# A change to a kernel

A Trainium2 kernel in Tile. Each change is traced through the code before it is run; then its result is given, and at the end why.

## The reference

~~~python
import math
import jax, jax.numpy as jnp
from jax import lax
import numpy as np
D_MODEL = 1024
BATCH = 1
SEQ = 1024
DEPTH = 1
CHUNK = 64
MIX_WIDTH = D_MODEL
RET_WIDTH = MIX_WIDTH // 2
CONV_WIDTH_CH = MIX_WIDTH - RET_WIDTH
RET_HEADS = 4
RET_HEAD_DIM = RET_WIDTH // RET_HEADS
CONV_GROUPS = 4
CONV_K = 3
D_FF = 2816
ROPE_BASE = 10000.0
N_IN_COLS = 4 * RET_WIDTH + 3 * CONV_WIDTH_CH
N_ADA = 6
EPS = 1e-6
kernel_name = 'hybrid_retention_shortconv_convffn_adaln'
def rms_norm(x, g):
    xf = x.astype(jnp.float32)
    y = xf * lax.rsqrt(jnp.mean(xf * xf, axis=-1, keepdims=True) + EPS)
    return (y * g.astype(jnp.float32)).astype(x.dtype)
def modulate(h, shift, scale):
    return h * (1.0 + scale[:, None, :]) + shift[:, None, :]
def causal_dwconv(x, w, b):
    ch = x.shape[-1]
    y = lax.conv_general_dilated(
        x, w[:, None, :].astype(x.dtype), window_strides=(1,),
        padding=[(CONV_K - 1, 0)], dimension_numbers=('NWC', 'WIO', 'NWC'),
        feature_group_count=ch)
    return y + b.astype(x.dtype)
def rotary(x, positions):
    dh = x.shape[-1]
    inv_freq = ROPE_BASE ** (-jnp.arange(0, dh, 2, dtype=jnp.float32) / dh)
    ang = positions.astype(jnp.float32)[..., None] * inv_freq
    cos = jnp.cos(ang)[:, :, None, :].astype(x.dtype)
    sin = jnp.sin(ang)[:, :, None, :].astype(x.dtype)
    x1, x2 = jnp.split(x, 2, axis=-1)
    return jnp.concatenate([x1 * cos - x2 * sin, x2 * cos + x1 * sin], axis=-1)
def chunk_retention(q, k, v, log_gamma):
    b, s, h, dk = q.shape
    dv = v.shape[-1]
    n = s // CHUNK
    q = q.reshape(b, n, CHUNK, h, dk).astype(jnp.float32) * (dk ** -0.5)
    k = k.reshape(b, n, CHUNK, h, dk).astype(jnp.float32)
    v = v.reshape(b, n, CHUNK, h, dv).astype(jnp.float32)
    j = jnp.arange(CHUNK, dtype=jnp.float32)
    intra_decay = jnp.exp(jnp.abs(j[:, None] - j[None, :])[None] * log_gamma[:, None, None])
    scores = jnp.einsum('bnihd,bnjhd->bnhij', q, k) * intra_decay
    intra = jnp.einsum('bnhij,bnjhv->bnihv', scores, v)
    k_w = jnp.exp((CHUNK - 1 - j)[:, None] * log_gamma[None, :])
    kv = jnp.einsum('bnjhd,jh,bnjhv->nbhdv', k, k_w, v)
    chunk_decay = jnp.exp(CHUNK * log_gamma)[None, :, None, None]
    def step(state, kv_n):
        return state * chunk_decay + kv_n, state
    _, prev = lax.scan(step, jnp.zeros((b, h, dk, dv), jnp.float32), kv)
    q_w = jnp.exp((j + 1.0)[:, None] * log_gamma[None, :])
    cross = jnp.einsum('bnihd,ih,nbhdv->bnihv', q, q_w, prev)
    return (intra + cross).reshape(b, s, h, dv)
def setup_inputs(seed: int = 0) -> dict:
    key = jax.random.key(seed)
    ks = jax.random.split(key, 20)
    f32 = jnp.float32
    nrm = lambda k, shape, scale: jax.random.normal(k, shape, f32) * scale
    x = jax.random.normal(ks[0], (BATCH, SEQ, D_MODEL), f32)
    c = jax.random.normal(ks[1], (BATCH, D_MODEL), f32)
    positions = jnp.broadcast_to(jnp.arange(SEQ, dtype=jnp.int32)[None, :], (BATCH, SEQ))
    return {
        'x': x,
        'c': c,
        'positions': positions,
        'w_ada': nrm(ks[2], (D_MODEL, N_ADA * D_MODEL), D_MODEL ** -0.5),
        'b_ada': nrm(ks[3], (N_ADA * D_MODEL,), 0.02),
        'norm1_g': 1.0 + nrm(ks[4], (D_MODEL,), 0.02),
        'w_in': nrm(ks[5], (D_MODEL, N_IN_COLS), D_MODEL ** -0.5),
        'conv_mix_w': nrm(ks[6], (CONV_K, CONV_WIDTH_CH), CONV_K ** -0.5),
        'conv_mix_b': nrm(ks[7], (CONV_WIDTH_CH,), 0.02),
        'ret_norm_g': 1.0 + nrm(ks[8], (RET_WIDTH,), 0.02),
        'conv_norm_g': 1.0 + nrm(ks[9], (CONV_WIDTH_CH,), 0.02),
        'w_out': nrm(ks[10], (MIX_WIDTH, D_MODEL), MIX_WIDTH ** -0.5),
        'norm2_g': 1.0 + nrm(ks[11], (D_MODEL,), 0.02),
        'w_up': nrm(ks[12], (D_MODEL, 2 * D_FF), D_MODEL ** -0.5),
        'conv_ffn_w': nrm(ks[13], (CONV_K, 2 * D_FF), CONV_K ** -0.5),
        'conv_ffn_b': nrm(ks[14], (2 * D_FF,), 0.02),
        'w_down': nrm(ks[15], (D_FF, D_MODEL), D_FF ** -0.5),
        'final_g': 1.0 + nrm(ks[16], (D_MODEL,), 0.02),
    }
def reference(x, c, positions, w_ada, b_ada, norm1_g, w_in, conv_mix_w, conv_mix_b,
              ret_norm_g, conv_norm_g, w_out, norm2_g, w_up, conv_ffn_w, conv_ffn_b,
              w_down, final_g):
    b, s, _ = x.shape
    log_gamma = jnp.log(1.0 - 2.0 ** (-5.0 - jnp.arange(RET_HEADS, dtype=jnp.float32)))
    for _layer in range(DEPTH):
        mod = jax.nn.silu(c) @ w_ada + b_ada
        sh1, sc1, gt1, sh2, sc2, gt2 = jnp.split(mod, N_ADA, axis=-1)
        h = modulate(rms_norm(x, norm1_g), sh1, sc1)
        proj = h @ w_in
        q, k, v, g, hc, gb, gc = jnp.split(proj, 7, axis=-1)
        q = rotary(q.reshape(b, s, RET_HEADS, RET_HEAD_DIM), positions)
        k = rotary(k.reshape(b, s, RET_HEADS, RET_HEAD_DIM), positions)
        v = v.reshape(b, s, RET_HEADS, RET_HEAD_DIM)
        o = chunk_retention(q, k, v, log_gamma)
        mu = jnp.mean(o, axis=-1, keepdims=True)
        var = jnp.mean(jnp.square(o - mu), axis=-1, keepdims=True)
        o = ((o - mu) * lax.rsqrt(var + EPS)).reshape(b, s, RET_WIDTH)
        ret_out = jax.nn.silu(g) * (o * ret_norm_g).astype(x.dtype)
        conv_y = gb * causal_dwconv(gc * hc, conv_mix_w, conv_mix_b)
        conv_out = rms_norm(conv_y, conv_norm_g)
        mixed = jnp.concatenate([ret_out, conv_out], axis=-1) @ w_out
        x = x + gt1[:, None, :] * mixed
        h = modulate(rms_norm(x, norm2_g), sh2, sc2)
        u = causal_dwconv(h @ w_up, conv_ffn_w, conv_ffn_b)
        ua, ub = jnp.split(u, 2, axis=-1)
        x = x + gt2[:, None, :] * ((jax.nn.silu(ua) * ub) @ w_down)
    return rms_norm(x, final_g)
_drawn_inputs = setup_inputs
def setup_inputs(seed=0):
    import zlib
    import numpy as np
    out = dict(_drawn_inputs(seed))
    spreads = {}
    factors = {'norm1_g': 3.384,
     'conv_mix_b': 64.0,
     'ret_norm_g': 44.594,
     'conv_norm_g': 54.29,
     'norm2_g': 12.014,
     'conv_ffn_b': 28.556,
     'final_g': 24.271}
    for name, (base, spread) in spreads.items():
        noise = np.random.default_rng([zlib.crc32(name.encode()), seed]).standard_normal(out[name].shape)
        drawn = base * np.exp(spread * noise) if base else spread * noise
        out[name] = __import__('jax').numpy.asarray(drawn.astype(out[name].dtype))
    for name, factor in factors.items():
        out[name] = (out[name] * factor).astype(out[name].dtype)
    return out
~~~

## The kernel

This version passes the check below. Parts that the changes do not touch are left out, as marked.

~~~python
import math
from contextlib import ExitStack
import numpy as np
import concourse.bass as bass
import concourse.tile as tile
from concourse import mybir
from concourse._compat import with_exitstack
F32 = mybir.dt.float32
F32R = mybir.dt.float32r
I32 = mybir.dt.int32
AF = mybir.ActivationFunctionType
ALU = mybir.AluOpType
PSUM = bass.MemoryType.PSUM
P = 128
T = 1024
D = 1024
KT = D // P
TB = T // P
H = 4
DFF = 2816
NF = DFF // P
EPS = 1e-6
PI_IN = 3.1415925
TWO_PI = 2.0 * math.pi
MAGIC_1 = 1.5 * 2.0**23
MAGIC_4096 = 1.5 * 2.0**35
C1 = 6.25
C2 = 68.0 / 2048.0
C3 = -75.0 / 2.0**22
C4 = 68.0 / 2.0**30
C5 = TWO_PI - C1 - C2 - C3 - C4
def consts():
# ... lines 33 to 37 left out
    sc = P ** -0.5
    mask = np.exp(dist[:, None, :] * lg[None, :, None]) * sc * seen[:, None, :]
# ... lines 40 to 44 left out
    small = np.concatenate([np.eye(P), kw, inv_freq], axis=1).astype(np.float32)
    return np.ascontiguousarray(big), np.ascontiguousarray(small), [float(g) for g in gam]
CONST_BIG, CONST_SMALL, GAMMA = consts()
@with_exitstack
def layer(ctx: ExitStack, tc: tile.TileContext, a: dict, out: bass.AP):
# ... lines 50 to 52 left out
    cst = ctx.enter_context(tc.tile_pool(name="cst", bufs=1))
    wts = ctx.enter_context(tc.tile_pool(name="wts", bufs=1))
    wk = ctx.enter_context(tc.tile_pool(name="wk", bufs=1))
    slab = ctx.enter_context(tc.tile_pool(name="slab", bufs=1))
    def w4(name):
        return wk.tile([P, T], F32, tag="w4", name=name, bufs=6)
    def mul_add(o, i0, s, i1):
        nc.vector.scalar_tensor_tensor(out=o, in0=i0, scalar=s, in1=i1, op0=ALU.mult, op1=ALU.add)
    def raw_tile(name):
        return wts.tile([P, 8, P], F32, tag="wr", name=name, bufs=3)
    def flat(t):
        return t.rearrange("p a b -> p (a b)")
    def split(raw, name, fold=None):
        src = flat(raw)
        if fold is not None:
            nc.gpsimd.tensor_tensor(out=src, in0=src, in1=fold, op=ALU.mult)
        hi = wts.tile([P, 1024], F32R, tag="wh", name=f"{name}_h", bufs=4)
        lo = wts.tile([P, 1024], F32R, tag="wl", name=f"{name}_l", bufs=4)
        nc.scalar.copy(hi, src)
        nc.vector.tensor_tensor(out=lo, in0=src, in1=hi.bitcast(F32), op=ALU.subtract)
        return hi, lo
    def mm3(ps, st, mv, start, stop):
        nc.tensor.matmul(ps, st[0], mv[0], start=start, stop=False)
# ... lines 76 to 87 stand in the diff
    nc.vector.memset(ones, 1.0)
    nhalf = cst.tile([P, 8], F32, name="nhalf")
    nc.vector.memset(nhalf, -0.5)
    halfpi = cst.tile([P, 1], F32, name="halfpi")
    nc.vector.memset(halfpi, math.pi / 2)
    def rows(dst, src):
        nc.sync.dma_start(dst, src.rearrange("(r q) -> r q", q=P))
    psA = tc.tile_pool(name="psA", bufs=1, space=PSUM)
# ... lines 96 to 105 stand in the diff
    def rstd_of(ss, n, name, w=1):
        r = cst.tile([P, w], F32, tag=f"rstd{w}", name=name, bufs=6)
        nc.gpsimd.tensor_scalar(out=r, in0=ss, scalar1=1.0 / n, scalar2=EPS, op0=ALU.mult, op1=ALU.add)
        nc.gpsimd.tensor_tensor(out=r, in0=r, in1=nhalf[:, :w], op=ALU.pow)
        return r
    def sumsq(src, junk, name):
# ... lines 112 to 160 stand in the diff
    def ada_acc(acc, w, k0, kn):
        for k in range(kn):
            s = scol[:, k0 + k : k0 + k + 1]
            if k0 + k == 0:
                nc.vector.tensor_scalar(out=acc, in0=w[:, k], scalar1=s, scalar2=None, op0=ALU.mult)
# ... lines 166 to 176 stand in the diff
        nc.sync.dma_start(raw.rearrange("p (k c) b -> p k (c b)", k=2), src.rearrange("(k p) c -> p k c", p=P))
        hi, lo = split(raw, name)
        return hi.rearrange("p (k c) -> p k c", k=2), lo.rearrange("p (k c) -> p k c", k=2)
    def tok_major(pieces, kp, ps, tb):
        for kk in range(2):
            k = 2 * kp + kk
# ... lines 183 to 214 stand in the diff
    for kp in range(4):
        for j in range(2):
# ... lines 217 to 266 stand in the diff
        t2 = t[:, 512:1024].rearrange("p (h w d) -> p h w d", h=H, w=2)
        c1 = cos[:, tb].unsqueeze(1).to_broadcast([P, 2 * H, 64])
        s1 = sin[:, tb].unsqueeze(1).to_broadcast([P, H, 64])
        p4 = ps.rearrange("p (h w d) -> p h w d", h=H, w=2)
        d4 = dst.rearrange("p (h w d) -> p h w d", h=H, w=2)
        nc.vector.tensor_tensor(
            out=t[:, 0:512].rearrange("p (h d) -> p h d", d=64), in0=ps.rearrange("p (h d) -> p h d", d=64), in1=c1, op=ALU.mult
        )
        nc.vector.tensor_tensor(out=t2[:, :, 0], in0=p4[:, :, 1], in1=s1, op=ALU.mult)
        nc.vector.tensor_tensor(out=t2[:, :, 1], in0=p4[:, :, 0], in1=s1, op=ALU.mult)
        nc.gpsimd.tensor_tensor(out=d4[:, :, 0], in0=t1[:, :, 0], in1=t2[:, :, 0], op=ALU.subtract)
        nc.gpsimd.tensor_tensor(out=d4[:, :, 1], in0=t1[:, :, 1], in1=t2[:, :, 1], op=ALU.add)
    gt1 = cst.tile([P, D], F32, tag="row", name="gt1", bufs=2)
    gt2 = cst.tile([P, D], F32, tag="row", name="gt2", bufs=2)
    m2 = cst.tile([P, 16], F32, name="m2")
    def ada_group(ps_of):
        for dst, c0 in ((gt1, 2048), (gt2, 5120)):
            nc.sync.dma_start(dst, a["b_ada"][c0 : c0 + D].partition_broadcast(P))
        for what, c0 in (("g1", 2048), ("sc", 4096), ("sh", 3072), ("g2", 5120)):
            for hf in range(2):
                c = c0 + hf * 512
                acc = cst.tile([P, 512], F32, tag="acc", name=f"acc_{what}_{hf}", bufs=2)
# ... lines 289 to 295 left out
                ps = ps_of(f"pada_{what}_{hf}")
                if what[0] == "g":
                    dst = (gt1 if what == "g1" else gt2)[:, hf * 512 : (hf + 1) * 512]
                    nc.tensor.matmul(ps[:, 0:512], ones, acc, start=True, stop=True)
                    nc.vector.tensor_tensor(out=dst, in0=ps[:, 0:512], in1=dst, op=ALU.add)
                else:
                    for j in range(4):
                        nc.tensor.matmul(ps[:, j : j + 1], acc[:, j * P : (j + 1) * P], ones[:, 0:1], start=True, stop=True)
                    b = ba[:, c // P : c // P + 4]
                    o = 0 if what == "sc" else 8
                    dst = m2[:, o + 4 * hf : o + 4 * hf + 4]
                    nc.vector.tensor_tensor(out=dst, in0=ps[:, 0:4], in1=b, op=ALU.add)
                    if what == "sc":
                        g = g2c[:, 4 * hf : 4 * hf + 4]
                        nc.vector.scalar_tensor_tensor(out=dst, in0=dst, scalar=1.0, in1=g, op0=ALU.add, op1=ALU.mult)
                yield
    ps_ada = [mA]
    ada = ada_group(lambda n: ps_ada[0](n))
    def ada_step(n):
        for _ in range(n):
            next(ada, None)
# ... lines 317 to 323 stand in the diff
            for j in range(4):
                tok_major(kp_, kp, ps2[j // 2][:, (j % 2) * 512 : (j % 2 + 1) * 512], hf * 4 + j)
# ... lines 326 to 345 stand in the diff
        for kp in range(4):
            for j in range(4):
                tok_major(qp_, kp, ps2[j // 2][:, (j % 2) * 512 : (j % 2 + 1) * 512], hf * 4 + j)
        for j in range(4):
            tb = hf * 4 + j
            rotary(q[j], ps2[j // 2][:, (j % 2) * 512 : (j % 2 + 1) * 512], tb, f"rq_{tb}")
        return q
    oT = []
    state = [None]
    def ret_block(blk, qb):
        hs = lambda h: slice(h * P, (h + 1) * P)
        kb = k_[:, blk]
        vb = v[:, blk]
        pk = rB(f"pkT_{blk}")
        for h in range(H):
            nc.tensor.transpose(pk[:, hs(h)], kb[:, hs(h)], ident)
# ... lines 362 to 376 left out
        prev = state[0]
# ... lines 378 to 414 left out
        for h in range(H):
            nc.scalar.activation(oT[h][:, blk * P : (blk + 1) * P], pT[:, hs(h)], AF.Copy, scale=rng[:, h : h + 1])
    def w_col_piece(w, c0, name, fold=None):
        raw = raw_tile(name)
        nc.sync.dma_start(raw, w[:, c0 : c0 + P].rearrange("(k p) c -> p k c", p=P))
        hi, lo = split(raw, name)
        return hi.rearrange("p (k c) -> p k c", k=KT), lo.rearrange("p (k c) -> p k c", k=KT)
    def feat_major(w, ps, mv_of, hfs=(0, 1)):
        for hf in hfs:
            for k in range(KT):
                mm3(ps[:, hf * 512 : (hf + 1) * 512], (w[0][:, k], w[1][:, k]), mv_of(k, hf), k == 0, k == KT - 1)
    def h1(k, hf):
        s = slice(hf * 512, (hf + 1) * 512)
        return hh[:, k, s], hl[:, k, s]
    q0 = q_half(0)
    for h in range(H):
# ... lines 431 to 445 stand in the diff
    def mix_put(kt, src):
        for hf in range(2):
            s = src[:, hf * 512 : (hf + 1) * 512]
            hi = mixes[hf][:, 0, kt]
            nc.scalar.copy(hi, s)
            nc.vector.tensor_tensor(out=mixes[hf][:, 1, kt], in0=s, in1=hi.bitcast(F32), op=ALU.subtract)
    sgs = [g_proj(h) for h in range(2)]
    ret_pool.__exit__(None, None, None)
    mix_pool = tc.tile_pool(name="mix_pool", bufs=1)
    mp = mix_pool.__enter__()
    mixes[0] = slab.tile([P, 2, KT, 512], F32R, tag="S2", name="mix0")
    mixes[1] = mp.tile([P, 2, KT, 512], F32R, name="mix1")
    for h in range(H):
        sg = sgs[h] if h < 2 else g_proj(h)
# ... lines 460 to 472 stand in the diff
        nc.scalar.activation(dst, src, AF.Identity, scale=w2, bias=b)
        mul_add(dst[:, 1:T], src[:, 0 : T - 1], w1, dst[:, 1:T])
        mul_add(dst[:, 2:T], src[:, 0 : T - 2], w0, dst[:, 2:T])
    for f in range(4):
# ... lines 477 to 485 stand in the diff
                nc.scalar.copy(t, ps)
            elif nm == "hc":
                nc.vector.tensor_tensor(out=t, in0=t, in1=ps, op=ALU.mult)
                y = w4(f"y_{f}")
                conv3(y, t, cmw[:, f : f + 1], cmw[:, 4 + f : 5 + f], cmw[:, 8 + f : 9 + f], cmb[:, f : f + 1])
            else:
                nc.vector.tensor_tensor(out=y, in0=y, in1=ps, op=ALU.mult)
                ys.append(y)
                if f == 0:
                    nc.scalar.activation(ssq, y, AF.Square)
                else:
# ... lines 497 to 514 stand in the diff
            nc.sync.dma_start(flat(raw), a["w_out"][k * P : (k + 1) * P, :])
            w = split(raw, f"wo_{tbs[0]}_{k}")
            for tb in tbs:
                m = mixes[tb // 4]
                s = slice((tb % 4) * P, (tb % 4 + 1) * P)
# ... lines 520 to 585 stand in the diff
        nc.scalar.activation(ta, ta, AF.Silu)
        g = NF + f
        conv3(tb_, pb, fc(0, g), fc(1, g), fc(2, g), fc(3, g))
        nc.vector.tensor_tensor(out=ta, in0=ta, in1=tb_, op=ALU.mult)
        hi = ap_.tile([P, T], F32R, tag="ah", name=f"ah_{f}", bufs=4)
        lo = ap_.tile([P, T], F32R, tag="al", name=f"al_{f}", bufs=4)
        nc.scalar.copy(hi, ta)
        nc.vector.tensor_tensor(out=lo, in0=ta, in1=hi.bitcast(F32), op=ALU.subtract)
        return hi, lo
    def down_w(f):
# ... lines 596 to 633 stand in the diff
]
def build(arrays):
    import concourse.bacc as bacc
    nc = bacc.Bacc("TRN2", target_bir_lowering=False, num_devices=1, dynamic_dma_scratch_size=1024)
    aps = {}
    for name, arr in arrays.items():
        aps[name] = nc.dram_tensor(name, arr.shape, mybir.dt.from_np(arr.dtype), kind="ExternalInput").ap()
    out = nc.dram_tensor("out_0_dram", (1, T, D), F32, kind="ExternalOutput").ap()
    with tile.TileContext(nc) as tc:
        layer(tc, {n.replace("in_", "", 1).rsplit("_dram", 1)[0]: ap for n, ap in aps.items()}, out)
    return nc
def pack(inputs):
    arrays = {f"in_{n}_dram": np.ascontiguousarray(inputs[n]) for n in _INS}
# ... lines 647 to 655 left out
~~~

## The check

Each version is built for the chip and then run in the instruction-level simulator with its race detector on. The run must end, and the outputs must be finite and agree with the reference within bounds. A version can fail by a data race, a semaphore race, a deadlock, NaN or inf, wrong values, a read of memory that it has not written, or a refusal by the build. The simulator fills memory that was never written with NaN and refuses most reads of bytes that still belong to an earlier tile. Tile gives a tile its slot at its first write; tiles of one tag take their slots in the order in which the code first writes them, while other ready work may be reordered; a deadlock over slots is found when the kernel is built.

## Change 1, to the kernel above

~~~diff
--- before.py
+++ after.py
@@ -76,12 +76,10 @@
         nc.tensor.matmul(ps, st[0], mv[1], start=False, stop=False)
         nc.tensor.matmul(ps, st[1], mv[0], start=False, stop=stop)
     small = cst.tile([P, P + H + 64], F32, name="small")
-    nc.sync.dma_start(small, a["const_small"])
     ident = small[:, 0:P]
     kwcol = small[:, P : P + H]
     invf = small[:, P + H :]
     crow = cst.tile([8, P], F32, name="crow")
-    nc.sync.dma_start(crow, a["c"].rearrange("o (r q) -> (o r) q", q=P))
     posi = cst.tile([8, P], I32, name="posi")
     vrow = cst.tile([92, P], F32, name="vrow")
     ones = cst.tile([P, P], F32, name="ones")
@@ -96,10 +94,6 @@
     psa = psA.__enter__()
     def mA(name):
         return psa.tile([P, 1024], F32, tag="mA", name=name, bufs=4)
-    pc = mA("pc")
-    nc.tensor.transpose(pc[:, 0:8], crow, ident[:8, :8])
-    scol = cst.tile([P, 8], F32, name="scol")
-    nc.scalar.activation(scol, pc[:, 0:8], AF.Silu)
     xnT_pool = tc.tile_pool(name="xnT_pool", bufs=1)
     xp = xnT_pool.__enter__()
     xnT = xp.tile([P, KT, T], F32, name="xnT")
@@ -112,49 +106,49 @@
         ss = cst.tile([P, 1], F32, tag="ss", name=name, bufs=6)
         nc.scalar.activation(junk, src, AF.Square, accum_out=ss)
         return ss
+    hh = slab.tile([P, KT, T], F32R, tag="S0", name="hh")
+    hl = slab.tile([P, KT, T], F32R, tag="S1", name="hl")
+    stage = slab.tile([P, 4, KT, 256], F32, tag="S2", name="stage")
     xts = {}
     def x_load(tb):
         if tb < TB:
-            xts[tb] = w4(f"x_{tb}")
+            xts[tb] = w4(f"x_{tb}") if tb < 6 else cst.tile([P, D], F32, tag="row", name=f"x_{tb}", bufs=2)
             nc.sync.dma_start(xts[tb], x[tb * P : (tb + 1) * P, :])
-    for tb in range(3):
+    ada_src = a["w_ada"][:, 0:2048].rearrange("(k p) (s c) -> p k s c", p=P, s=2)
+    def ada1_load(k):
+        w = stage[:, k % 4]
+        for j in range(2):
+            nc.sync.dma_start(w[:, :, j * P : (j + 1) * P], ada_src[:, :, j, k * P : (k + 1) * P])
+    TA = 6
+    TOK_A = TA * P
+    nc.sync.dma_start(crow, a["c"].rearrange("o (r q) -> (o r) q", q=P))
+    x_load(0)
+    nc.sync.dma_start(small, a["const_small"])
+    for tb in range(1, TA):
         x_load(tb)
-    nc.sync.dma_start(posi, a["positions"].rearrange("o (r q) -> (o r) q", q=P))
+    pc = mA("pc")
+    nc.tensor.transpose(pc[:, 0:8], crow, ident[:8, :8])
+    scol = cst.tile([P, 8], F32, name="scol")
+    nc.scalar.activation(scol, pc[:, 0:8], AF.Silu)
+    ada1_load(0)
     rows(vrow[0:48], a["b_ada"])
     rows(vrow[48:56], a["norm1_g"])
-    rows(vrow[56:64], a["norm2_g"])
-    rows(vrow[64:68], a["ret_norm_g"])
-    rows(vrow[68:72], a["conv_norm_g"])
-    for t in range(3):
-        rows(vrow[72 + 4 * t : 76 + 4 * t], a["conv_mix_w"][t])
-    rows(vrow[84:88], a["conv_mix_b"])
-    for tb in range(TB):
+    def x_norm(tb):
         xt = xts[tb]
-        xn = w4(f"xn_{tb}")
-        ss = sumsq(xt, xn, f"ss1_{tb}")
+        ss = sumsq(xt, hl[:, tb], f"ss1_{tb}")
         r = rstd_of(ss, D, f"r1_{tb}")
-        nc.vector.tensor_scalar(out=xn, in0=xt, scalar1=r, scalar2=None, op0=ALU.mult)
-        x_load(tb + 3)
+        nc.vector.tensor_scalar(out=xt, in0=xt, scalar1=r, scalar2=None, op0=ALU.mult)
         pt = mA(f"xT_{tb}")
         for k in range(KT):
-            nc.tensor.transpose(pt[:, k * P : (k + 1) * P], xn[:, k * P : (k + 1) * P], ident)
+            nc.tensor.transpose(pt[:, k * P : (k + 1) * P], xt[:, k * P : (k + 1) * P], ident)
         dst = xnT[:, :, tb * P : (tb + 1) * P]
         src = pt.rearrange("p (k t) -> p k t", k=KT)
-        if tb % 2:
+        if tb % 3 == 2:
+            nc.scalar.copy(dst, src)
+        else:
             nc.vector.tensor_copy(dst, src)
-        else:
-            nc.scalar.copy(dst, src)
-    pv = mA("pv")
-    nc.tensor.transpose(pv[:, 0:88], vrow[:88], ident[:88, :88])
-    vcol = cst.tile([P, 88], F32, name="vcol")
-    nc.vector.tensor_copy(vcol, pv[:, 0:88])
-    ba = vcol[:, 0:48]
-    g1c = vcol[:, 48:56]
-    g2c = vcol[:, 56:64]
-    rng = vcol[:, 64:68]
-    cng = vcol[:, 68:72]
-    cmw = vcol[:, 72:84]
-    cmb = vcol[:, 84:88]
+    for tb in range(TA):
+        x_norm(tb)
     def ada_load(dst, k0, kn, c0, cn):
         src = a["w_ada"][k0 * P : (k0 + kn) * P, c0 : c0 + cn]
         nc.sync.dma_start(dst, src.rearrange("(k p) c -> p k c", p=P))
@@ -166,11 +160,6 @@
             else:
                 mul_add(acc, w[:, k], s, acc)
     adac = cst.tile([P, 32], F32, name="adac")
-    hh = slab.tile([P, KT, T], F32R, tag="S0", name="hh")
-    hl = slab.tile([P, KT, T], F32R, tag="S1", name="hl")
-    vk = slab.tile([P, 2, TB, 512], F32, tag="S2", name="vk")
-    v = vk[:, 0]
-    k_ = vk[:, 1]
     def w_in_piece(c0, kp, name):
         raw = raw_tile(name)
         src = a["w_in"][kp * 256 : (kp + 1) * 256, c0 : c0 + 512]
@@ -183,32 +172,89 @@
             st = (hh[:, k, tb * P : (tb + 1) * P], hl[:, k, tb * P : (tb + 1) * P])
             mv = (pieces[kp][0][:, kk], pieces[kp][1][:, kk])
             mm3(ps, st, mv, k == 0, k == KT - 1)
-    pvs = [mA(f"pv_{i}") for i in range(3)]
-    vp = []
-    for k in range(KT):
-        wa = [raw_tile(f"ada1_{k}_{j}") for j in range(2)]
-        for j, c0 in enumerate((1024, 0)):
-            ada_load(wa[j], 0, 8, c0 + k * P, P)
-        if k % 2 == 0:
-            vp.append(w_in_piece(1024, k // 2, f"wv_{k // 2}"))
+    vp = [w_in_piece(1024, 0, "wv_0")]
+    ada1_load(1)
+    nc.sync.dma_start(posi, a["positions"].rearrange("o (r q) -> (o r) q", q=P))
+    rows(vrow[56:64], a["norm2_g"])
+    rows(vrow[64:68], a["ret_norm_g"])
+    rows(vrow[68:72], a["conv_norm_g"])
+    nc.sync.dma_start(vrow[72:84], a["conv_mix_w"].rearrange("t (r q) -> (t r) q", q=P))
+    rows(vrow[84:88], a["conv_mix_b"])
+    pv1 = mA("pv1")
+    nc.tensor.transpose(pv1[:, 0:56], vrow[:56], ident[:56, :56])
+    vcol = cst.tile([P, 88], F32, name="vcol")
+    nc.vector.tensor_copy(vcol[:, 0:56], pv1[:, 0:56])
+    ba = vcol[:, 0:48]
+    g1c = vcol[:, 48:56]
+    g2c = vcol[:, 56:64]
+    rng = vcol[:, 64:68]
+    cng = vcol[:, 68:72]
+    cmw = vcol[:, 72:84]
+    cmb = vcol[:, 84:88]
+    b1p = cst.tile([P, 8], F32, name="b1p")
+    nc.vector.tensor_scalar(out=b1p, in0=ba[:, 8:16], scalar1=1.0, scalar2=None, op0=ALU.add)
+    NDVE = 5
+    def ada1(k):
+        w = stage[:, k % 4]
+        for kt in range(NDVE):
+            s = scol[:, kt : kt + 1]
+            if kt == 0:
+                nc.vector.tensor_scalar(out=w[:, 0], in0=w[:, 0], scalar1=s, scalar2=None, op0=ALU.mult)
+            else:
+                mul_add(w[:, 0], w[:, kt], s, w[:, 0])
+        for kt in range(NDVE, KT):
+            nc.scalar.activation(w[:, kt], w[:, kt], AF.Copy, scale=scol[:, kt : kt + 1])
+            if kt > NDVE:
+                nc.gpsimd.tensor_tensor(out=w[:, NDVE], in0=w[:, NDVE], in1=w[:, kt], op=ALU.add)
+        nc.gpsimd.tensor_tensor(out=w[:, 0], in0=w[:, 0], in1=w[:, NDVE], op=ALU.add)
+        if k + 2 < KT:
+            if k % 2 == 0:
+                vp.append(w_in_piece(1024, k // 2 + 1, f"wv_{k // 2 + 1}"))
+            ada1_load(k + 2)
+    def ada1_col(k):
+        w = stage[:, k % 4]
         pa = mA(f"pa_{k}")
         for j in range(2):
-            acc = cst.tile([P, 512], F32, tag="acc", name=f"acc1_{k}_{j}", bufs=2)
-            ada_acc(acc[:, 0:P], wa[j], 0, 8)
-            nc.tensor.matmul(pa[:, j : j + 1], acc[:, 0:P], ones[:, 0:1], start=True, stop=True)
-        sc = adac[:, 2 * k : 2 * k + 1]
-        sh = adac[:, 2 * k + 1 : 2 * k + 2]
-        nc.vector.tensor_scalar(out=sc, in0=pa[:, 0:1], scalar1=ba[:, 8 + k : 9 + k], scalar2=1.0, op0=ALU.add, op1=ALU.add)
-        nc.vector.tensor_scalar(out=sh, in0=pa[:, 1:2], scalar1=ba[:, k : k + 1], scalar2=None, op0=ALU.add)
-        nc.vector.tensor_scalar(out=sc, in0=sc, scalar1=g1c[:, k : k + 1], scalar2=None, op0=ALU.mult)
-        xk = xnT[:, k]
-        nc.vector.tensor_scalar(out=xk, in0=xk, scalar1=sc, scalar2=sh, op0=ALU.mult, op1=ALU.add)
-        nc.scalar.copy(hh[:, k], xk)
-        nc.vector.tensor_tensor(out=hl[:, k], in0=xk, in1=hh[:, k].bitcast(F32), op=ALU.subtract)
-        for tb in range(6):
+            nc.tensor.matmul(pa[:, j : j + 1], w[:, 0, j * P : (j + 1) * P], ones[:, 0:1], start=True, stop=True)
+        sh = adac[:, 2 * k : 2 * k + 1]
+        sc = adac[:, 2 * k + 1 : 2 * k + 2]
+        nc.vector.tensor_scalar(out=sc, in0=pa[:, 1:2], scalar1=b1p[:, k : k + 1], scalar2=g1c[:, k : k + 1], op0=ALU.add, op1=ALU.mult)
+        nc.vector.tensor_scalar(out=sh, in0=pa[:, 0:1], scalar1=ba[:, k : k + 1], scalar2=None, op0=ALU.add)
+    def mod1(k, t0, t1):
+        xk = xnT[:, k, t0:t1]
+        nc.scalar.activation(xk, xk, AF.Identity, scale=adac[:, 2 * k + 1 : 2 * k + 2], bias=adac[:, 2 * k : 2 * k + 1])
+        nc.scalar.copy(hh[:, k, t0:t1], xk)
+        nc.vector.tensor_tensor(out=hl[:, k, t0:t1], in0=xk, in1=hh[:, k, t0:t1].bitcast(F32), op=ALU.subtract)
+    ada1(0)
+    ada1_col(0)
+    mod1(0, 0, TOK_A)
+    ada1(1)
+    ada1_col(1)
+    pvs = [mA(f"pv_{i}") for i in range(3)]
+    for k in range(KT):
+        if k + 1 < KT:
+            mod1(k + 1, 0, TOK_A)
+        if k + 2 < KT:
+            ada1(k + 2)
+        if k in (5, 6):
+            x_load(1 + k)
+        if k == 3:
+            pv2 = mA("pv2")
+            nc.tensor.transpose(pv2[:, 0:88], vrow[:88], ident[:88, :88])
+            nc.vector.tensor_copy(vcol[:, 56:88], pv2[:, 56:88])
+        for tb in range(TA):
             st = (hh[:, k, tb * P : (tb + 1) * P], hl[:, k, tb * P : (tb + 1) * P])
             mv = (vp[k // 2][0][:, k % 2], vp[k // 2][1][:, k % 2])
             mm3(pvs[tb // 2][:, (tb % 2) * 512 : (tb % 2 + 1) * 512], st, mv, k == 0, k == KT - 1)
+        if k + 2 < KT:
+            ada1_col(k + 2)
+        if k in (5, 6):
+            x_norm(1 + k)
+    for k in range(KT):
+        mod1(k, TOK_A, T)
+    vk = slab.tile([P, 2, TB, 512], F32, tag="S2", name="vk")
+    v = vk[:, 0]
+    k_ = vk[:, 1]
     for i in range(3):
         nc.scalar.copy(v[:, 2 * i : 2 * i + 2], pvs[i].rearrange("p (t c) -> p t c", t=2))
     p67 = mA("pv_67")
@@ -217,50 +263,6 @@
             tok_major(vp, kp, p67[:, j * 512 : (j + 1) * 512], 6 + j)
     nc.scalar.copy(v[:, 6:8], p67.rearrange("p (t c) -> p t c", t=2))
     xnT_pool.__exit__(None, None, None)
-    tab = cst.tile([P, 2 * H * P], F32, tag="tab", name="tab")
-    nc.sync.dma_start(tab, a["const_big"])
-    mask = tab[:, 0 : H * P]
-    qwt = tab[:, H * P :]
-    cos = cst.tile([P, TB, 64], F32, name="cos")
-    sin = cst.tile([P, TB, 64], F32, name="sin")
-    posf = cst.tile([8, P], F32, name="posf")
-    nc.vector.tensor_copy(posf, posi)
-    pp = mA("pp")
-    nc.tensor.transpose(pp[:, 0:8], posf, ident[:8, :8])
-    posc = cst.tile([P, 8], F32, name="posc")
-    nc.vector.tensor_copy(posc, pp[:, 0:8])
-    ra = w4("rope_a")
-    rb = w4("rope_b")
-    ang, nh, nl, tmp = ra[:, 0:512], ra[:, 512:1024], rb[:, 0:512], rb[:, 512:1024]
-    for tb in range(TB):
-        nc.vector.tensor_scalar(out=ang[:, tb * 64 : (tb + 1) * 64], in0=invf, scalar1=posc[:, tb : tb + 1], scalar2=None, op0=ALU.mult)
-    def vs(o, i, s1, op0, s2=None, op1=None):
-        if op1 is None:
-            nc.vector.tensor_scalar(out=o, in0=i, scalar1=s1, scalar2=None, op0=op0)
-        else:
-            nc.vector.tensor_scalar(out=o, in0=i, scalar1=s1, scalar2=s2, op0=op0, op1=op1)
-    vs(nh, ang, 1.0 / TWO_PI, ALU.mult, MAGIC_4096, ALU.add)
-    vs(nh, nh, -MAGIC_4096, ALU.add)
-    mul_add(ang, nh, -C1, ang)
-    mul_add(ang, nh, -C2, ang)
-    mul_add(ang, nh, -C3, ang)
-    mul_add(tmp, nh, -C4, ang)
-    vs(nl, tmp, 1.0 / TWO_PI, ALU.mult, MAGIC_1, ALU.add)
-    vs(nl, nl, -MAGIC_1, ALU.add)
-    mul_add(ang, nl, -C1, ang)
-    mul_add(ang, nl, -C2, ang)
-    mul_add(ang, nh, -C4, ang)
-    mul_add(ang, nl, -C3, ang)
-    mul_add(ang, nh, -C5, ang)
-    mul_add(ang, nl, -(C4 + C5), ang)
-    vs(tmp, ang, math.pi, ALU.is_gt, -TWO_PI, ALU.mult)
-    vs(nl, ang, -math.pi, ALU.is_lt, TWO_PI, ALU.mult)
-    nc.vector.tensor_tensor(out=tmp, in0=tmp, in1=nl, op=ALU.add)
-    nc.vector.tensor_tensor(out=ang, in0=ang, in1=tmp, op=ALU.add)
-    vs(ang, ang, PI_IN, ALU.min, -PI_IN, ALU.max)
-    nc.scalar.activation(sin.rearrange("p a b -> p (a b)"), ang, AF.Sin)
-    nc.scalar.activation(tmp, ang, AF.Abs)
-    nc.scalar.activation(cos.rearrange("p a b -> p (a b)"), tmp, AF.Sin, scale=-1.0, bias=halfpi)
     def rotary(dst, ps, tb, name):
         t = w4(name)
         t1 = t[:, 0:512].rearrange("p (h w d) -> p h w d", h=H, w=2)
@@ -317,7 +319,50 @@
     kp_ = []
     for i in range(4):
         kp_.append(w_in_piece(512, i, f"wk_{i}"))
-        ada_step(1)
+    tab = cst.tile([P, 2 * H * P], F32, tag="tab", name="tab")
+    nc.sync.dma_start(tab, a["const_big"])
+    mask = tab[:, 0 : H * P]
+    qwt = tab[:, H * P :]
+    cos = cst.tile([P, TB, 64], F32, name="cos")
+    sin = cst.tile([P, TB, 64], F32, name="sin")
+    posf = cst.tile([8, P], F32, name="posf")
+    nc.vector.tensor_copy(posf, posi)
+    pp = mA("pp")
+    nc.tensor.transpose(pp[:, 0:8], posf, ident[:8, :8])
+    posc = cst.tile([P, 8], F32, name="posc")
+    nc.vector.tensor_copy(posc, pp[:, 0:8])
+    ra = w4("rope_a")
+    rb = w4("rope_b")
+    ang, nh, nl, tmp = ra[:, 0:512], ra[:, 512:1024], rb[:, 0:512], rb[:, 512:1024]
+    for tb in range(TB):
+        nc.vector.tensor_scalar(out=ang[:, tb * 64 : (tb + 1) * 64], in0=invf, scalar1=posc[:, tb : tb + 1], scalar2=None, op0=ALU.mult)
+    def vs(o, i, s1, op0, s2=None, op1=None):
+        if op1 is None:
+            nc.vector.tensor_scalar(out=o, in0=i, scalar1=s1, scalar2=None, op0=op0)
+        else:
+            nc.vector.tensor_scalar(out=o, in0=i, scalar1=s1, scalar2=s2, op0=op0, op1=op1)
+    vs(nh, ang, 1.0 / TWO_PI, ALU.mult, MAGIC_4096, ALU.add)
+    vs(nh, nh, -MAGIC_4096, ALU.add)
+    mul_add(ang, nh, -C1, ang)
+    mul_add(ang, nh, -C2, ang)
+    mul_add(ang, nh, -C3, ang)
+    mul_add(tmp, nh, -C4, ang)
+    vs(nl, tmp, 1.0 / TWO_PI, ALU.mult, MAGIC_1, ALU.add)
+    vs(nl, nl, -MAGIC_1, ALU.add)
+    mul_add(ang, nl, -C1, ang)
+    mul_add(ang, nl, -C2, ang)
+    mul_add(ang, nh, -C4, ang)
+    mul_add(ang, nl, -C3, ang)
+    mul_add(ang, nh, -C5, ang)
+    mul_add(ang, nl, -(C4 + C5), ang)
+    vs(tmp, ang, math.pi, ALU.is_gt, -TWO_PI, ALU.mult)
+    vs(nl, ang, -math.pi, ALU.is_lt, TWO_PI, ALU.mult)
+    nc.vector.tensor_tensor(out=tmp, in0=tmp, in1=nl, op=ALU.add)
+    nc.vector.tensor_tensor(out=ang, in0=ang, in1=tmp, op=ALU.add)
+    vs(ang, ang, PI_IN, ALU.min, -PI_IN, ALU.max)
+    nc.scalar.activation(sin.rearrange("p a b -> p (a b)"), ang, AF.Sin)
+    nc.scalar.activation(tmp, ang, AF.Abs)
+    nc.scalar.activation(cos.rearrange("p a b -> p (a b)"), tmp, AF.Sin, scale=-1.0, bias=halfpi)
     for hf in range(2):
         ps2 = [mA(f"pk_{hf}_{i}") for i in range(2)]
         for kp in range(4):
@@ -326,20 +371,22 @@
         for j in range(4):
             tb = hf * 4 + j
             rotary(k_[:, tb], ps2[j // 2][:, (j % 2) * 512 : (j % 2 + 1) * 512], tb, f"rk_{tb}")
+        ada_step(2)
     psA.__exit__(None, None, None)
+    psR = tc.tile_pool(name="psR", bufs=1, space=PSUM)
+    psr = psR.__enter__()
     psB = tc.tile_pool(name="psB", bufs=1, space=PSUM)
     psb = psB.__enter__()
     def mB(name):
         return psb.tile([P, 1024], F32, tag="mB", name=name, bufs=2)
     def rB(name):
-        return psb.tile([P, 512], F32, tag="rB", name=name, bufs=4)
+        return psr.tile([P, 512], F32, tag="rB", name=name, bufs=4)
     ps_ada[0] = rB
     ret_pool = tc.tile_pool(name="ret_pool", bufs=1)
     rp = ret_pool.__enter__()
     qp_ = []
     for i in range(4):
         qp_.append(w_in_piece(0, i, f"wq_{i}"))
-        ada_step(1)
     def q_half(hf):
         q = [rp.tile([P, 512], F32, tag="q", name=f"q_{hf}_{j}", bufs=6) for j in range(4)]
         ps2 = [mB(f"pq_{hf}_{i}") for i in range(2)]
@@ -431,15 +478,17 @@
         oT.append(w4(f"oT_{h}"))
     for blk in range(4):
         ret_block(blk, q0[blk])
+        ada_step(1)
     q1 = q_half(1)
     for blk in range(4, 8):
         ret_block(blk, q1[blk - 4])
+        ada_step(1)
     mixes = [None, None]
     def g_proj(h):
         w = w_col_piece(a["w_in"], 1536 + h * P, f"wg_{h}")
-        ada_step(2)
         ps = mB(f"pg_{h}")
         feat_major(w, ps, h1)
+        ada_step(1)
         sg = w4(f"sg_{h}")
         nc.scalar.activation(sg, ps, AF.Silu)
         return sg
@@ -460,13 +509,12 @@
         nc.vector.tensor_tensor(out=sg, in0=sg, in1=oT[h], op=ALU.mult)
         mix_put(h, sg)
     psB.__exit__(None, None, None)
+    psR.__exit__(None, None, None)
     psC = tc.tile_pool(name="psC", bufs=1, space=PSUM)
     psc = psC.__enter__()
     def mC(name):
-        return psc.tile([P, 1024], F32, tag="mC", name=name, bufs=3)
-    def nC(name):
-        return psc.tile([P, 1024], F32, tag="nC", name=name, bufs=1)
-    ps_ada[0] = nC
+        return psc.tile([P, 1024], F32, tag="mC", name=name, bufs=4)
+    ps_ada[0] = mC
     ssq = cst.tile([P, T], F32, tag="tab", name="ssq")
     ys = []
     def conv3(dst, src, w0, w1, w2, b):
@@ -477,9 +525,9 @@
         pss = []
         for nm, c0 in (("gc", 3072), ("hc", 2048), ("gb", 2560)):
             w = w_col_piece(a["w_in"], c0 + f * P, f"w{nm}_{f}")
-            ada_step(1)
             ps = mC(f"p{nm}_{f}")
             feat_major(w, ps, h1)
+            ada_step(2)
             pss.append(ps)
             if nm == "gc":
                 t = w4(f"gc_{f}")
@@ -497,18 +545,33 @@
                     nc.scalar.activation(t, y, AF.Square)
                     nc.gpsimd.tensor_tensor(out=ssq, in0=ssq, in1=t, op=ALU.add)
     ada_step(40)
-    pr = nC("pr")
-    for hf in range(2):
-        nc.tensor.matmul(pr[:, hf * 512 : (hf + 1) * 512], ones, ssq[:, hf * 512 : (hf + 1) * 512], start=True, stop=True)
-    R = w4("R")
-    nc.vector.tensor_scalar(out=R, in0=pr, scalar1=1.0 / 512, scalar2=EPS, op0=ALU.mult, op1=ALU.add)
-    nc.gpsimd.tensor_tensor(out=R, in0=R, in1=nhalf[:, 0:1].to_broadcast([P, T]), op=ALU.pow)
-    for f in range(4):
-        nc.vector.scalar_tensor_tensor(out=ys[f], in0=ys[f], scalar=cng[:, f : f + 1], in1=R, op0=ALU.mult, op1=ALU.mult)
-        mix_put(4 + f, ys[f])
+    conv_norm = {}
+    def conv_norm_1():
+        pr = mC("pr")
+        for tb in range(TB):
+            nc.tensor.matmul(pr[:, tb : tb + 1], ssq[:, tb * P : (tb + 1) * P], ones[:, 0:1], start=True, stop=True)
+        ssc = cst.tile([P, TB], F32, name="ssc")
+        nc.vector.tensor_copy(ssc, pr[:, 0:TB])
+        rc = rstd_of(ssc, 512, "rc", TB)
+        dg = w4("diag")
+        nc.vector.tensor_tensor(
+            out=dg.rearrange("p (a b) -> p a b", a=TB),
+            in0=ident.unsqueeze(1).to_broadcast([P, TB, P]),
+            in1=rc.unsqueeze(2).to_broadcast([P, TB, P]),
+            op=ALU.mult,
+        )
+        conv_norm["dg"] = dg
+    def conv_norm_2():
+        R = mC("R")
+        dg = conv_norm["dg"]
+        for hf in range(2):
+            nc.tensor.matmul(R[:, hf * 512 : (hf + 1) * 512], ones, dg[:, hf * 512 : (hf + 1) * 512], start=True, stop=True)
+        for f in range(4):
+            nc.vector.scalar_tensor_tensor(out=ys[f], in0=ys[f], scalar=cng[:, f : f + 1], in1=R, op0=ALU.mult, op1=ALU.mult)
+            mix_put(4 + f, ys[f])
     x1 = slab.tile([P, TB, D], F32, tag="S0", name="x1")
     h2 = [slab.tile([P, 2, KT, 512], F32R, tag="S1", name="h2_0"), None]
-    def out_mm(tbs):
+    def out_mm(tbs, after):
         ps = {tb: mC(f"po_{tb}") for tb in tbs}
         for k in range(KT):
             raw = raw_tile(f"wo_{tbs[0]}_{k}")
@@ -520,66 +583,76 @@
                 for ch in range(2):
                     c = slice(ch * 512, (ch + 1) * 512)
                     mm3(ps[tb][:, c], (m[:, 0, k, s], m[:, 1, k, s]), (w[0][:, c], w[1][:, c]), k == 0, k == KT - 1)
+            if k in after:
+                after[k]()
         return ps
-    def out_evac(ps, tb):
+    xn2 = {}
+    def norm2(ps, tb, add):
         xt = w4(f"xr_{tb}")
         nc.sync.dma_start(xt, x[tb * P : (tb + 1) * P, :])
         t = w4(f"t1_{tb}")
         nc.vector.tensor_tensor(out=t, in0=ps, in1=gt1, op=ALU.mult)
-        nc.gpsimd.tensor_tensor(out=x1[:, tb], in0=t, in1=xt, op=ALU.add)
+        add.tensor_tensor(out=x1[:, tb], in0=t, in1=xt, op=ALU.add)
         ss = sumsq(x1[:, tb], t, f"ss2_{tb}")
         r = rstd_of(ss, D, f"r2_{tb}")
         nc.vector.tensor_scalar(out=t, in0=x1[:, tb], scalar1=r, scalar2=None, op0=ALU.mult)
-        pt = nC(f"x1T_{tb}")
+        xn2[tb] = t
+    def norm2_T(tb):
+        t = xn2[tb]
+        pt = mC(f"x1T_{tb}")
         for k in range(KT):
             nc.tensor.transpose(pt[:, k * P : (k + 1) * P], t[:, k * P : (k + 1) * P], ident)
         s = slice((tb % 4) * P, (tb % 4 + 1) * P)
         hd = h2[tb // 4]
         for k in range(KT):
             c = slice(k * P, (k + 1) * P)
-            nc.vector.tensor_scalar(
-                out=t[:, c], in0=pt[:, c], scalar1=m2[:, k : k + 1], scalar2=m2[:, 8 + k : 9 + k], op0=ALU.mult, op1=ALU.add
-            )
+            sc, sh = m2[:, k : k + 1], m2[:, 8 + k : 9 + k]
+            if k % 2:
+                nc.scalar.activation(t[:, c], pt[:, c], AF.Identity, scale=sc, bias=sh)
+            else:
+                nc.vector.tensor_scalar(out=t[:, c], in0=pt[:, c], scalar1=sc, scalar2=sh, op0=ALU.mult, op1=ALU.add)
         t3 = t.rearrange("p (k t) -> p k t", k=KT)
         nc.scalar.copy(hd[:, 0, :, s], t3)
         nc.vector.tensor_tensor(out=hd[:, 1, :, s], in0=t3, in1=hd[:, 0, :, s].bitcast(F32), op=ALU.subtract)
-    for tbs in ((0, 1, 2), (3, 4, 5), (6, 7)):
-        ps = out_mm(tbs)
-        if tbs[0] == 3:
-            h2[1] = slab.tile([P, 2, KT, 512], F32R, tag="S2", name="h2_1")
-        for tb in tbs:
-            out_evac(ps[tb], tb)
-    mix_pool.__exit__(None, None, None)
-    psC.__exit__(None, None, None)
-    psD = tc.tile_pool(name="psD", bufs=1, space=PSUM)
-    psd = psD.__enter__()
-    a_pool = tc.tile_pool(name="a_pool", bufs=1)
-    ap_ = a_pool.__enter__()
     fcol = cst.tile([P, 4 * 2 * NF], F32, name="fcol")
     frow = w4("frow")
     for t in range(4):
         src = a["conv_ffn_w"][t] if t < 3 else a["conv_ffn_b"]
         rows(frow[: 2 * NF, t * P : (t + 1) * P], src)
-    pf = psd.tile([P, 1024], F32, tag="up", name="pf", bufs=2)
+    ps = out_mm((0, 1, 2), {1: conv_norm_1, 2: conv_norm_2})
+    for tb in range(3):
+        norm2(ps[tb], tb, nc.gpsimd)
+    pf = mC("pf")
     for t in range(4):
         nc.tensor.transpose(pf[:, t * 2 * NF : (t + 1) * 2 * NF], frow[: 2 * NF, t * P : (t + 1) * P], ident[: 2 * NF, : 2 * NF])
     nc.vector.tensor_copy(fcol, pf[:, : 8 * NF])
+    ps = out_mm((3, 4, 5), {3: lambda: norm2_T(0), 4: lambda: norm2_T(1), 5: lambda: norm2_T(2)})
+    h2[1] = slab.tile([P, 2, KT, 512], F32R, tag="S2", name="h2_1")
+    for tb in range(3, 6):
+        norm2(ps[tb], tb, nc.gpsimd)
+    ps = out_mm((6, 7), {3: lambda: norm2_T(3), 5: lambda: norm2_T(4)})
+    for tb in range(6, 8):
+        norm2(ps[tb], tb, nc.vector)
+    mix_pool.__exit__(None, None, None)
+    a_pool = tc.tile_pool(name="a_pool", bufs=1)
+    ap_ = a_pool.__enter__()
     def fc(t, f):
         return fcol[:, t * 2 * NF + f : t * 2 * NF + f + 1]
     def h2_of(k, hf):
         return h2[hf][:, 0, k], h2[hf][:, 1, k]
-    def up(f):
+    def up_mm(f):
         wa = w_col_piece(a["w_up"], f * P, f"wa_{f}")
         wb = w_col_piece(a["w_up"], DFF + f * P, f"wb_{f}")
-        pa = psd.tile([P, 1024], F32, tag="up", name=f"ua_{f}", bufs=2)
-        pb = psd.tile([P, 1024], F32, tag="up", name=f"ub_{f}", bufs=2)
-        if f < 1:
-            for hf in range(2):
-                feat_major(wa, pa, h2_of, (hf,))
-                feat_major(wb, pb, h2_of, (hf,))
+        return wa, wb
+    def up(f, pre=None):
+        if pre is None:
+            wa, wb = up_mm(f)
+            pa = mC(f"ua_{f}")
+            feat_major(wa, pa, h2_of)
+            pb = mC(f"ub_{f}")
+            feat_major(wb, pb, h2_of)
         else:
-            feat_major(wa, pa, h2_of)
-            feat_major(wb, pb, h2_of)
+            pa, pb = pre
         ta = w4(f"ta_{f}")
         tb_ = w4(f"tb_{f}")
         conv3(ta, pa, fc(0, f), fc(1, f), fc(2, f), fc(3, f))
@@ -596,38 +669,97 @@
         raw = raw_tile(f"wd_{f}")
         nc.sync.dma_start(flat(raw), a["w_down"][f * P : (f + 1) * P, :])
         return split(raw, f"wd_{f}", fold=gt2)
-    def down(fs, acts, last):
-        ws = [down_w(f) for f in fs]
+    def down_mm(ps, tb, fs, ws, acts, all_fs, chs=(0, 1)):
+        s = slice(tb * P, (tb + 1) * P)
+        for ch in chs:
+            c = slice(ch * 512, (ch + 1) * 512)
+            for f in fs:
+                hi, lo = acts[f]
+                mm3(ps[:, c], (hi[:, s], lo[:, s]), (ws[f][0][:, c], ws[f][1][:, c]), f == all_fs[0], f == all_fs[-1])
+    def down(fs, acts):
+        ws = {f: down_w(f) for f in fs}
         for tb in range(TB):
-            s = slice(tb * P, (tb + 1) * P)
-            ps = psd.tile([P, 1024], F32, tag="dn", name=f"dn_{fs[0]}_{tb}", bufs=2)
-            for ch in range(2):
-                c = slice(ch * 512, (ch + 1) * 512)
-                for i, f in enumerate(fs):
-                    hi, lo = acts[f]
-                    mm3(ps[:, c], (hi[:, s], lo[:, s]), (ws[i][0][:, c], ws[i][1][:, c]), i == 0, i == len(fs) - 1)
+            ps = mC(f"dn_{fs[0]}_{tb}")
+            down_mm(ps, tb, fs, ws, acts, fs)
             nc.vector.tensor_tensor(out=x1[:, tb], in0=ps, in1=x1[:, tb], op=ALU.add)
-            if last:
-                y = w4(f"y_out_{tb}")
-                ss = sumsq(x1[:, tb], y, f"ss3_{tb}")
-                r = rstd_of(ss, D, f"r3_{tb}")
-                nc.vector.scalar_tensor_tensor(out=y, in0=x1[:, tb], scalar=r, in1=fg, op0=ALU.mult, op1=ALU.mult)
-                nc.sync.dma_start(out[s, :], y)
+    def down_last(fs, acts):
+        ws = {f: down_w(f) for f in fs}
+        ps = {}
+        for tb in range(4):
+            ps[tb] = mC(f"dn_{fs[0]}_{tb}")
+            down_mm(ps[tb], tb, fs[:-1], ws, acts, fs)
+        for tb in range(TB):
+            if tb < 4:
+                down_mm(ps[tb], tb, fs[-1:], ws, acts, fs)
+            elif tb < TB - 1:
+                ps[tb] = mC(f"dn_{fs[0]}_{tb}")
+                down_mm(ps[tb], tb, fs, ws, acts, fs)
+            else:
+                halves = [mC(f"dn_last_{ch}") for ch in range(2)]
+                for ch in range(2):
+                    down_mm(halves[ch], tb, fs, ws, acts, fs, (ch,))
+                final_last(halves)
+            if tb < TB - 1:
+                pin(nc.vector.tensor_tensor(out=x1[:, tb], in0=ps[tb], in1=x1[:, tb], op=ALU.add))
+                final_a(tb)
+                if tb:
+                    final_b(tb - 1)
+    fin = {}
+    pin = tc.keep_in_program_order
+    def final_a(tb):
+        y = w4(f"y_out_{tb}")
+        ss = sumsq(x1[:, tb], y, f"ss3_{tb}")
+        fin[tb] = y, rstd_of(ss, D, f"r3_{tb}")
+    def final_b(tb):
+        y, r = fin[tb]
+        pin(nc.vector.scalar_tensor_tensor(out=y, in0=x1[:, tb], scalar=r, in1=fg, op0=ALU.mult, op1=ALU.mult))
+        nc.sync.dma_start(out[tb * P : (tb + 1) * P, :], y)
+    def final_last(ps):
+        tb = TB - 1
+        y = w4("y_out_last")
+        xs = x1[:, tb]
+        half = [slice(0, 512), slice(512, 1024)]
+        ss = [cst.tile([P, 1], F32, name=f"ss3_last_{i}") for i in range(2)]
+        for i, c in enumerate(half):
+            pin(nc.vector.tensor_tensor(out=xs[:, c], in0=ps[i][:, c], in1=xs[:, c], op=ALU.add))
+            pin(nc.scalar.activation(y[:, c], xs[:, c], AF.Square, accum_out=ss[i]))
+            if i == 0:
+                pin(nc.gpsimd.tensor_scalar(out=ss[0], in0=ss[0], scalar1=1.0 / D, scalar2=EPS, op0=ALU.mult, op1=ALU.add))
+                final_b(tb - 1)
+            pin(nc.vector.tensor_tensor(out=xs[:, c], in0=xs[:, c], in1=fg[:, c], op=ALU.mult))
+        r = cst.tile([P, 1], F32, name="r3_last")
+        pin(nc.gpsimd.tensor_scalar(out=r, in0=ss[1], scalar1=1.0 / D, scalar2=ss[0], op0=ALU.mult, op1=ALU.add))
+        pin(nc.gpsimd.tensor_tensor(out=r, in0=r, in1=nhalf[:, 0:1], op=ALU.pow))
+        pin(nc.vector.tensor_scalar(out=y[:, half[0]], in0=xs[:, half[0]], scalar1=r, scalar2=None, op0=ALU.mult))
+        pin(nc.scalar.activation(y[:, half[1]], xs[:, half[1]], AF.Copy, scale=r))
+        for c in half:
+            nc.sync.dma_start(out[tb * P : (tb + 1) * P, c], y[:, c])
     fg = cst.tile([P, D], F32, tag="row", name="fg", bufs=2)
     nc.sync.dma_start(fg, a["final_g"].partition_broadcast(P))
     G = 2
     acts = {}
     prev = None
-    for g0 in range(0, NF, G):
+    wa, wb = up_mm(0)
+    first = mC("ua_0"), mC("ub_0")
+    feat_major(wa, first[0], h2_of, (0,))
+    norm2_T(5)
+    norm2_T(6)
+    feat_major(wb, first[1], h2_of, (0,))
+    norm2_T(7)
+    feat_major(wa, first[0], h2_of, (1,))
+    feat_major(wb, first[1], h2_of, (1,))
+    for g0 in range(0, NF - 2, G):
         fs = list(range(g0, g0 + G))
         for f in fs:
-            acts[f] = up(f)
+            acts[f] = up(f, first if f == 0 else None)
         if prev:
-            down(prev, acts, False)
+            down(prev, acts)
         prev = fs
-    down(prev, acts, True)
+    for f in (NF - 2, NF - 1):
+        acts[f] = up(f)
+    down_last(list(range(NF - 4, NF)), acts)
     a_pool.__exit__(None, None, None)
-    psD.__exit__(None, None, None)
+    psC.__exit__(None, None, None)
 _INS = [
     "x", "c", "positions", "w_ada", "b_ada", "norm1_g", "w_in", "conv_mix_w", "conv_mix_b", "ret_norm_g",
     "conv_norm_g", "w_out", "norm2_g", "w_up", "conv_ffn_w", "conv_ffn_b", "w_down", "final_g",
~~~

### Trace

1. The diff, in order.
   - Constant and `c` loads move; `pc`/`scol` move down.
   - `hh`, `hl` and a new `stage` (tags S0, S1, S2) are made early. `x_0..x_5` use `w4`, `x_6`, `x_7` use tag "row".
   - `x_norm` normalises `xt` in place and sends the junk of `sumsq` to `hl[:, tb]`.
   - `vrow` loads are reordered; `vcol` is written in two parts through `pv1` and `pv2`.
   - `ada1`, `ada1_col`, `mod1` replace the modulation loop; the v projection is pipelined with them. `x_norm(6)` and `x_norm(7)` run inside that loop.
   - The rope tables move after the `kp_` pieces; `ada_step` calls are spread differently.
   - `rB` gets its own pool psR; psC has four `mC` tiles; psD is gone.
   - The conv norm uses `ssc`, `rc`, a diagonal `dg` and a ones matmul.
   - `norm2`/`norm2_T` are split, with callbacks inside `out_mm`.
   - `up` takes preissued tiles; `down_last`, `final_a/b/last` and `pin` are new.

2. Slab sizes. `stage` is 4 x 8 x 256 x 4 = 32768 B per partition. `vk` is 2 x 8 x 512 x 4 = 32768 B. They share S2, and `vk` is first written by `nc.scalar.copy(v[:, 2 * i ...` after the last `ada1_col(7)` in the code, so stage is read out by then. The slot size is unchanged.

3. Tag "row", bufs=2. `x_6` and `x_7` take the two slots at k=5 and k=6, and `x_norm` finishes with both before the psA part ends. `gt1` and `gt2` are first written at `ada_step(2)`, later in the code. `fg` comes after the last `gt1` read in `norm2(7)`. No cycle appears.

4. `vrow` and `vcol`. Does `pv1` read rows not yet written? It reads `vrow[:56]`: rows 0-47 from `b_ada` and 48-55 from `norm1_g`, both loaded before. `pv2` reads 88 rows: 56-63, 64-67, 68-71, 72-83 and 84-87 are all loaded by then. The merged `(t r) q` load gives 3 x 4 = 12 rows in the order of the removed three. `vcol[:, 56:88]` is written at k=3, before `g2c`, `rng`, `cng` are used. The operands are written in time.

5. PSUM in psA: `mA` is 2 banks x 4 = 8 banks. From k=0 `pvs` holds three, and `pa_k`, `pv2`, `xT_6`, `xT_7` use the fourth in turn, each drained by its own copy or tensor_scalar. `p67` comes last. It fits and nothing waits in a circle.

6. `ada1` arithmetic. `ada_src` with s=2 puts column 0-1023 (shift) at j=0 and 1024-2047 (scale) at j=1. `ada1_col` takes `sh` from `pa[:, 0:1]` and `sc` from `pa[:, 1:2]`; `b1p` is `ba[:, 8:16]` + 1, and the add/mult gives (scale + bias + 1) * g1. The partial sum over kt 0-4 on VectorE and 5-7 scaled on ScalarE then added on GpSimd covers all eight. `stage[:, k % 4]` is refilled by `ada1_load(k + 2)`: for k=2 it is slot 0, whose reader `ada1_col(0)` came earlier. The values match.

7. The junk target. `sumsq` runs `nc.scalar.activation(junk, src, AF.Square, accum_out=ss)`, and the call is `ss = sumsq(xt, hl[:, tb], ...)`. `hl` is `[P, KT, T]`, so `hl[:, tb]` is the whole low-part plane of feature block tb, 1024 tokens wide. For tb 0 to 5, in `for tb in range(TA): x_norm(tb)`, no `mod1` has run. `mod1(0, 0, 768)` and the later ones overwrite the squares in tokens 0-767, and the closing `mod1(k, TOK_A, T)` overwrites 768-1023. Those six planes are clean before use.

8. Is the same true for tb 6 and 7? Loop by hand:
   - k=4: `mod1(5, 0, 768)`; matmuls read plane 4; no `x_norm`.
   - k=5: `mod1(6, 0, 768)` writes `hl[:, 6, 0:768]` with the low parts. Matmuls read plane 5. Then `if k in (5, 6): x_norm(1 + k)` is `x_norm(6)`, and its Square writes all of `hl[:, 6]`, tokens 0-767 included.
   - k=6: `mod1(7, 0, 768)` writes `hl[:, 7, 0:768]`. Matmuls read `hl[:, 6, 0:768]`, now the squares of token block 6's x. Then `x_norm(7)` writes all of `hl[:, 7]`.
   - k=7: `mod1` is skipped, as k + 1 = 8. Matmuls read `hl[:, 7, 0:768]`, the squares of block 7.
   
   Tile keeps the writes in program order by their overlap, so this is ordered and no race.

9. Does a later line restore them? The tail loop is `mod1(k, TOK_A, T)`, tokens 768-1023 only. The next writer of S1 is `h2_0`, after the projections. So `hl[:, 6:8, 0:768]` stays as squares for v, k, q, g and the conv projections.

10. Size. `mm3` adds `st[1] * mv[0]`, so in `tok_major` form each of the 768 tokens gains the sum over 256 features of x² times w_in, instead of a tiny residue. x² has mean about 1 and w_in is about 1/32, so the error is about sqrt(256 * 3)/32, or 0.9, against projections of a few units. Squares of finite x are finite and written, so neither NaN nor an unwritten read follows.

11. Remaining places. psR (4 x 1 bank) and psB (2 x 2) give 8 banks and close in stack order before psC, 4 x 2. At `conv_norm_1` w4 holds four `ys`, `frow` and `dg`, six of six; `conv_norm_2` frees `ys` before `norm2(0)`. Three `po` tiles plus one of `pr`, `R`, `x1T` fill four `mC` slots. In `conv_norm_2`, `R` is the single PSUM input. `down_last` holds acts 18-21, four of four, with four `wh`/`wl` pairs; start is at f=18, stop at f=21. `final_last` adds ss[1]/D to ss[0]/D + EPS, the right mean. `tc.keep_in_program_order` is not defined in the printed lines, so nothing is concluded from it.

12. Forecast: the build and run are expected to finish without a cycle. The certain fault on every schedule is the overwrite of `hl` planes 6 and 7 by `x_norm(6)` and `x_norm(7)` after `mod1` filled them, which gives finite values far from the reference.

Verdict before the run: it gives wrong values (chance of passing: 3 in 100).

### Result

The version gave wrong values.

~~~text
output 0 (1, 1024, 1024): relative error 4.908e-01 (under 2e-2 is asked for); farthest at (0, 509, 326): 47.50777053833008 for -105.947265625
~~~

## Trying a fix

Steps 8 and 9 found it: `x_norm(6)` and `x_norm(7)` square into filled `hl` planes. Token 509, value 47.50777053833008 for -105.947265625, lies within the unrestored 0-767; relative error 4.908e-01 fits. Their junk needs memory holding nothing live: a `w4` tile, free since the first six blocks.

~~~diff
--- before.py
+++ after.py
@@ -136,5 +136,5 @@
     def x_norm(tb):
         xt = xts[tb]
-        ss = sumsq(xt, hl[:, tb], f"ss1_{tb}")
+        ss = sumsq(xt, hl[:, tb] if tb < TA else w4(f"xq_{tb}"), f"ss1_{tb}")
         r = rstd_of(ss, D, f"r1_{tb}")
         nc.vector.tensor_scalar(out=xt, in0=xt, scalar1=r, scalar2=None, op0=ALU.mult)
~~~

Planes 6 and 7 of `hl` keep the low parts from `mod1`, while blocks 0 to 5 still use planes overwritten later. The two added `w4` tiles come after `x_0` to `x_5`, whose transposes precede them, and each is released after its Square, so six slots suffice and the space total is unchanged. The tile has the same 1024 columns. A second value fault hidden by the large error remains the main risk, but the other steps found none. Chance of passing: 90 in 100.

The patched version passed the check.

The run confirms that with the junk of blocks 6 and 7 moved to `w4`, the outputs agree; the patched version was not run on a chip. The patch cures the fault, since the Squares of blocks 6 and 7 no longer land in `hl`. It gives up only the choice of `hl` as scratch for two blocks, which now pass through the slots of `w4`. The other printed `sumsq` calls already use their own tiles.

## Why change 1 failed

A plane may serve as scratch only while it holds no data that is still to be read, unless later writes restore every overwritten part before it is read. The rule comes from the code: the Square writes its elementwise output as well as the sum. The kernel before the change was protected because `sumsq` wrote into its own `w4` tile `xn`. A chip would be harmed too (not run), since executing in program order gives these same values.

The trace in hindsight. The forecast was right. Step 8 decided it, by running k = 5 and k = 6 by hand, and step 9 closed the escape by noting how far the tail loop reaches.

A false phrase: step 5, on `mA` in psA, says "`p67` comes last". Step 6 also misnames a slot: `ada1_load(k + 2)` refills `stage[:, (k + 2) % 4]`, not `stage[:, k % 4]`. Its example, slot 0 for k=2, is right, and so is its conclusion.

Step 10 counted the term of `tok_major`; its square root is 0.87, which it gives as 0.9. In `feat_major` form the same planes enter as `mv[1]` by `st[0]`. Step 11 left `tc.keep_in_program_order` open because its definition is not printed. The first result settles that it builds and runs, and that the pools and slots fit. The patched version's pass bears out that no second fault in the values lay behind the first.

To carry over. When a change sends an unused elementwise output into a buffer that gets real data later, compare the full extent of each such write with the first real write to that region, in every iteration, especially those moved into a pipelined loop. Check also that any later rewrite covers the whole extent.
